# A change to a kernel

A Trainium2 kernel in Tile. Each change is traced through the code before it is run; then its result is given, and at the end why.

## The inputs

From the reference program:

~~~python
D_MODEL = 1024
BATCH = 1
SEQ = 1024
DEPTH = 2
MEM_LEN = 256
EPS = 1e-6
GLA_HEADS = 4
GLA_DV = 96
GLA_DK = 48
GLA_QK = GLA_HEADS * GLA_DK
GLA_WIDTH = GLA_HEADS * GLA_DV
GLA_GATE_RANK = 16
GLA_TAU = 16.0
GLA_CHUNK = 64
CONV_WIDTH = 256
CONV_K = 3
MLA_HEADS = 6
MLA_NOPE = 64
MLA_ROPE = 32
MLA_V = 64
MLA_Q_RANK = 256
MLA_KV_RANK = 256
MLA_WIDTH = MLA_HEADS * MLA_V
ROPE_BASE = 10000.0
Q_BLOCK = 128
D_MIX = GLA_WIDTH + CONV_WIDTH + MLA_WIDTH
MEM_HEADS = 4
MEM_HEAD_DIM = 128
MEM_INNER = MEM_HEADS * MEM_HEAD_DIM
IN_SPLITS = (GLA_QK, GLA_QK, GLA_WIDTH, GLA_GATE_RANK, GLA_WIDTH,
             CONV_WIDTH, CONV_WIDTH, CONV_WIDTH, CONV_WIDTH,
             MLA_Q_RANK, MLA_KV_RANK, MLA_ROPE, MLA_WIDTH)
IN_WIDTH = sum(IN_SPLITS)
kernel_name = 'hybrid_gla_shortconv_mla_memory_trunk'
_drawn_inputs = setup_inputs
def setup_inputs(seed: int = 0) -> dict:
    key = jax.random.key(seed)
    ks = jax.random.split(key, 24)
    f32 = jnp.float32
    def dense(k, fan_in, fan_out):
        return jax.random.normal(k, (DEPTH, fan_in, fan_out), f32) * (fan_in ** -0.5)
    def gain(k, n):
        return 1.0 + 0.02 * jax.random.normal(k, (DEPTH, n), f32)
    x = jax.random.normal(ks[0], (BATCH, SEQ, D_MODEL), f32)
    mem = jax.random.normal(ks[1], (BATCH, MEM_LEN, D_MODEL), f32)
    offset = jax.random.randint(ks[2], (BATCH, 1), 0, 1024, dtype=jnp.int32)
    positions = jnp.arange(SEQ, dtype=jnp.int32)[None, :] + offset
    return {
        'x': x,
        'mem': mem,
        'positions': positions,
        'norm_mix': gain(ks[3], D_MODEL),
        'w_in': dense(ks[4], D_MODEL, IN_WIDTH),
        'gla_w_gate': dense(ks[5], GLA_GATE_RANK, GLA_QK),
        'gla_b_gate': 0.02 * jax.random.normal(ks[6], (DEPTH, GLA_QK), f32),
        'gla_norm': gain(ks[7], GLA_DV),
        'conv_w': jax.random.normal(ks[8], (DEPTH, CONV_K, CONV_WIDTH), f32) * (CONV_K ** -0.5),
        'mla_q_norm': gain(ks[9], MLA_Q_RANK),
        'mla_w_uq': dense(ks[10], MLA_Q_RANK, MLA_HEADS * (MLA_NOPE + MLA_ROPE)),
        'mla_kv_norm': gain(ks[11], MLA_KV_RANK),
        'mla_w_ukv': dense(ks[12], MLA_KV_RANK, MLA_HEADS * (MLA_NOPE + MLA_V)),
        'w_out': dense(ks[13], D_MIX, D_MODEL),
        'norm_xattn': gain(ks[14], D_MODEL),
        'norm_mem': gain(ks[15], D_MODEL),
        'mem_wq': dense(ks[16], D_MODEL, MEM_INNER),
        'mem_wk': dense(ks[17], D_MODEL, MEM_INNER),
        'mem_wv': dense(ks[18], D_MODEL, MEM_INNER),
        'mem_wo': dense(ks[19], MEM_INNER, D_MODEL),
        'norm_final': 1.0 + 0.02 * jax.random.normal(ks[20], (D_MODEL,), f32),
    }
def setup_inputs(seed=0):
    import zlib
    import numpy as np
    out = dict(_drawn_inputs(seed))
    spreads = {}
    factors = {'gla_b_gate': 8.0,
     'gla_norm': 5.538,
     'mla_q_norm': 8.0,
     'mla_kv_norm': 8.0,
     'norm_xattn': 8.0,
     'norm_mem': 8.0,
     'norm_final': 2.95}
    for name, (base, spread) in spreads.items():
        noise = np.random.default_rng([zlib.crc32(name.encode()), seed]).standard_normal(out[name].shape)
        drawn = base * np.exp(spread * noise) if base else spread * noise
        out[name] = __import__('jax').numpy.asarray(drawn.astype(out[name].dtype))
    for name, factor in factors.items():
        out[name] = (out[name] * factor).astype(out[name].dtype)
    return out
~~~

## The kernel

This version passes the check below. Parts that the changes do not touch are left out, as marked.

~~~python
import math
from contextlib import ExitStack
import numpy as np
import concourse.bass as bass
import concourse.tile as tile
from concourse import mybir
from concourse._compat import with_exitstack
F32 = mybir.dt.float32
F32R = mybir.dt.float32r
I32 = mybir.dt.int32
U32 = mybir.dt.uint32
AF = mybir.ActivationFunctionType
ALU = mybir.AluOpType
AX = mybir.AxisListType
P = 128
D = 1024
S = 1024
NT = S // P
KT = D // P
DEPTH = 2
MEM = 256
EPS = 1e-6
DK = 48
DV = 96
CH = 64
NCHUNK = S // CH
TAU = 16.0
HEADS = 6
MHEADS = 4
SCALE = 1.0 / math.sqrt(96)
XSCALE = 1.0 / math.sqrt(128)
NWIN = 25
NEG = -1e30
def weave(*gens):
    live = [[g, n, 0.0] for g, n in gens]
    while live:
        for item in list(live):
            item[2] += item[1]
            while item[2] >= 1.0:
                item[2] -= 1.0
                try:
                    next(item[0])
                except StopIteration:
                    live.remove(item)
                    break
def chain(*gens):
    for g in gens:
        yield from g
def run(g):
    for _ in g:
        pass
BUFS = {"s": 64, "p": 9, "pt": 4, "tq": 1}
BANKS = {"mm": 2, "S": 3, "t": 2, "v": 1}
class Trunk:
    def __init__(self, ctx, tc, A, depth=DEPTH, dbg=None):
        self.tc = tc
        self.nc = tc.nc
        self.A = A
        self.depth = depth
        self.dbg = dbg or {}
        self.cp = ctx.enter_context(tc.tile_pool(name="cp", bufs=1))
        self.sp = ctx.enter_context(tc.tile_pool(name="sp", bufs=1))
        self.wp = ctx.enter_context(tc.tile_pool(name="wp", bufs=1))
        self.mp = ctx.enter_context(tc.tile_pool(name="mp", bufs=1))
        self.dp = ctx.enter_context(tc.tile_pool(name="dp", bufs=1, space=bass.MemoryType.DRAM))
        self.pp = ctx.enter_context(tc.tile_pool(name="pp", bufs=1, space=bass.MemoryType.PSUM))
    def g(self, name, dtype=F32, tag="s", shape=None):
        return self.sp.tile(shape or [P, 512], dtype, tag=tag, bufs=BUFS[tag], name=name)
    def g2(self, name, dtype=F32, tag="s"):
        return [self.g(f"{name}_{c}", dtype, tag) for c in range(2)]
    def parts(self, name):
        return self.g2(name + "_h", F32R), self.g2(name + "_l", F32R)
    def psum(self, tag, name, shape=None):
        return self.pp.tile(shape or [P, 512], F32, tag=tag, bufs=BANKS[tag], name=name)
    def small(self, name, n=4):
        return self.mp.tile([P, n], F32, tag="small", bufs=16, name=name)
    def wload(self, ap, shape, name, eng=None):
        nc = self.nc
        raw = self.wp.tile(shape, F32, tag="wr", bufs=2, name=name + "_r")
        hi = self.wp.tile(shape, F32R, tag="w", bufs=6, name=name + "_h")
        lo = self.wp.tile(shape, F32R, tag="w", bufs=6, name=name + "_l")
        nc.sync.dma_start(raw, ap)
        n = shape[1]
        nc.scalar.copy(hi, raw)
        step = max(1, n // 2)
        for a in range(0, n, step):
            b = slice(a, a + step)
            self.sub(eng or nc.gpsimd, lo[:, b], raw[:, b], hi[:, b])
        return hi, lo
    def wtile(self, ap, name, k=KT, eng=None):
        hi, lo = self.wload(ap.rearrange("p (k c) -> p k c", k=k), [P, k, ap.shape[1] // k], name, eng)
        return lambda kk: (hi[:, kk, :], lo[:, kk, :])
    def sub(self, eng, lo, src, hi):
        eng.tensor_tensor(lo, src, hi.bitcast(F32), op=ALU.subtract)
    def mul(self, eng, out, a, b):
        eng.tensor_tensor(out, a, b, op=ALU.mult)
    def split(self, hi, lo, src, g=None, eng=None):
        nc = self.nc
        eng = eng or nc.vector
        if g is None:
            nc.scalar.copy(hi, src)
            self.sub(eng, lo, src, hi)
        else:
            nc.scalar.activation(hi, src, AF.Copy, scale=g)
            nc.vector.scalar_tensor_tensor(lo, src, g, hi.bitcast(F32), op0=ALU.mult, op1=ALU.subtract)
    def setup(self):
        nc, A, cp = self.nc, self.A, self.cp
        nc.scalar.preload_act_table_set("natural_log_exp_and_others")
        self.ident = cp.tile([P, P], F32, name="ident")
        nc.sync.dma_start(self.ident, A["c_ident"])
        self.ones = cp.tile([P, P], F32, name="ones")
        nc.vector.memset(self.ones, 1.0)
        self.eps = cp.tile([P, 1], F32, name="eps")
        nc.vector.memset(self.eps, EPS)
        self.gains = cp.tile([P, A["gains"].shape[1]], F32, name="gains")
        nc.sync.dma_start(self.gains, A["gains"])
    def setup2(self):
        nc, A, cp = self.nc, self.A, self.cp
        self.tri = cp.tile([P, P], F32, name="tri")
        nc.sync.dma_start(self.tri, A["c_tri"])
        self.gmask = cp.tile([P, P], F32, name="gmask")
        nc.sync.dma_start(self.gmask, A["c_gmask"])
        self.cmask = cp.tile([P, 256], F32, name="cmask")
        nc.sync.dma_start(self.cmask, A["c_cmask"])
        self.dup = cp.tile([64, P], F32, name="dup")
        nc.sync.dma_start(self.dup, A["c_dup"])
        self.atb = []
        for i in range(2):
            a = cp.tile([P, 2 * P], F32, name=f"atb{i}")
            nc.gpsimd.memset(a, 0.0)
            self.atb.append(a)
        self.atn = 0
    def gain(self, l, what, i=0):
        off = GOFF[(l, what)] + i
        return self.gains[:, off : off + 1]
    def rope_args(self):
        nc, A, cp = self.nc, self.A, self.cp
        self.te = cp.tile([P, S], F32, name="te")
        self.to = cp.tile([P, S], F32, name="to")
        posi = self.g("posi", I32, "p")
        for c in range(2):
            nc.sync.dma_start(
                posi[64 * c : 64 * c + 64], A["positions"][:, c * 512 : c * 512 + 512].broadcast_to([64, 512])
            )
        e = nc.vector
        ang = self.g("ang", tag="p")
        nc.vector.tensor_copy(ang, posi)
        o = GOFF["rope"]
        invf, ca, cb, cc = (self.gains[:, o + i : o + i + 1] for i in range(4))
        e.tensor_scalar(ang, ang, invf, 1.0, op0=ALU.mult, op1=ALU.mult)
        n = self.g("ropen", tag="p")
        magic = 1.5 * 2.0**23
        for inv, pieces in RED:
            e.tensor_scalar(n, ang, inv, magic, op0=ALU.mult, op1=ALU.add)
            e.tensor_scalar(n, n, -magic, 1.0, op0=ALU.add, op1=ALU.mult)
            for c in pieces:
                e.scalar_tensor_tensor(ang, n, -c, ang, op0=ALU.mult, op1=ALU.add)
        nc.scalar.activation(n, ang, AF.Abs)
        e.tensor_scalar(ang, ang, cb, cc, op0=ALU.mult, op1=ALU.add)
        e.scalar_tensor_tensor(ang, n, ca, ang, op0=ALU.mult, op1=ALU.add)
        pi = float(np.float32(math.pi))
        if pi > math.pi:
            pi = float(np.nextafter(np.float32(pi), np.float32(0)))
        e.tensor_scalar(ang, ang, pi, -pi, op0=ALU.min, op1=ALU.max)
        e.memset(self.te[0:64], 1.0)
        e.memset(self.to[64:128], 1.0)
        self.ang = ang
    def rope_tables(self):
        nc = self.nc
        for c in range(2):
            cs = slice(c * 512, c * 512 + 512)
            src = self.ang[64 * c : 64 * c + 64]
            nc.scalar.activation(self.te[64:128, cs], src, AF.Sin)
            nc.scalar.activation(self.to[0:64, cs], src, AF.Sin)
        ins = nc.scalar.preload_act_table_set("natural_log_exp_and_others")
        self.tc.keep_in_program_order(ins)
    def rstd_half(self, acc, out, n, name, scale=None, tag="mm"):
        nc = self.nc
        ps = self.psum(tag, f"{name}_ms")
        nc.tensor.matmul(ps, self.ones, acc, start=True, stop=True)
        nc.scalar.activation(out, ps, AF.Ln, scale=1.0 / n, bias=self.eps)
        nc.scalar.activation(out, out, AF.Exp, scale=-0.5)
        if scale is not None:
            nc.vector.tensor_scalar(out, out, scale, None, op0=ALU.mult)
    def begin_stream(self, l, what):
        self.xn = []
        self.acc = None
        self.norm_of = (l, what)
    def absorb(self, m, ht, c, name, src=None, acc_eng=None):
        nc = self.nc
        l, what = self.norm_of
        if c == 0:
            self.xn.append(([None, None], [None, None]))
            if m == 0:
                self.acc = self.g2(f"{name}_acc", tag="p")
        for i, n in enumerate("hl"):
            self.xn[m][i][c] = self.g(f"{name}_x{m}_{n}{c}", F32R)
        xh, xl = self.xn[m]
        s = ht if src is None else src
        self.split(xh[c], xl[c], s, self.gain(l, what, m))
        if m == 0:
            nc.scalar.activation(self.acc[c], s, AF.Square)
        else:
            sq = self.g(f"{name}_sq{m}_{c}", tag="pt")
            nc.scalar.activation(sq, s, AF.Square)
            (acc_eng or nc.vector).tensor_tensor(self.acc[c], self.acc[c], sq, op=ALU.add)
        nc.sync.dma_start(self.hd[m][c], ht)
    def mm3(self, ps, a, b, first, last, **k):
        nc = self.nc
        nc.tensor.matmul(ps, a[0], b[0], start=first, stop=False, **k)
        nc.tensor.matmul(ps, a[0], b[1], start=False, stop=False, **k)
        nc.tensor.matmul(ps, a[1], b[0], start=False, stop=last, **k)
    def proj(self, ps, w, xs, c):
        n = len(xs)
        for k in range(n):
            xh, xl = xs[k]
            self.mm3(ps, w(k), (xh[c], xl[c]), k == 0, k == n - 1)
    def prelude(self):
        nc, A = self.nc, self.A
        self.hd = [[self.dp.tile([P, 512], F32, name=f"hd{m}_{c}") for c in range(2)] for m in range(KT)]
        xt = [None] * NT
        def load(c):
            for t in range(4 * c, 4 * c + 4):
                xt[t] = self.g2(f"x{t}")
                for f in range(2):
                    nc.sync.dma_start(xt[t][f], A["x"][t * P : (t + 1) * P, f * 512 : f * 512 + 512])
        load(0)
        self.first = [self.wtile(A["w_in"][0, i], f"win0_{i}") for i in range(3)]
        load(1)
        self.begin_stream(0, "mix")
        for c in range(2):
            for m in range(KT):
                ps = self.psum("t", f"xt{m}_{c}")
                for j in range(4):
                    src = xt[c * 4 + j][m // 4]
                    nc.tensor.transpose(
                        ps[:, j * P : (j + 1) * P], src[:, (m % 4) * P : (m % 4 + 1) * P], self.ident
                    )
                ht = self.g(f"h0_{m}_{c}", tag="pt")
                nc.vector.tensor_copy(ht, ps)
                self.absorb(m, ht, c, "h0", src=ps, acc_eng=nc.gpsimd)
    def mem_prelude(self):
        nc, A = self.nc, self.A
        self.memd = [self.dp.tile([P, 2, MEM], F32, name=f"memd{g}") for g in range(4)]
        ms = []
        for t in range(2):
            s = self.g2(f"mem{t}")
            r = self.small(f"memr{t}", 2)
            for f in range(2):
                nc.sync.dma_start(s[f], A["mem"][t * P : (t + 1) * P, f * 512 : f * 512 + 512])
                sq = self.g(f"memsq{t}_{f}", tag="pt")
                nc.scalar.activation(sq, s[f], AF.Square, accum_out=r[:, f : f + 1])
            nc.vector.tensor_tensor(r[:, 0:1], r[:, 0:1], r[:, 1:2], op=ALU.add)
# ... lines 254 to 259 left out
        for g in range(4):
            ps = self.psum("t", f"memt_{g}")
            for j in range(2):
                k = 2 * g + j
                for t in range(2):
# ... lines 265 to 267 left out
                    )
            mt = self.g(f"memT{g}", tag="pt")
            nc.vector.tensor_copy(mt, ps)
            nc.sync.dma_start(self.memd[g].rearrange("p k c -> p (k c)"), mt)
            yield
    def win(self, l, i, name, dst, tags=("mm", "mm")):
        w = self.first[i] if l == 0 and i < 3 else self.wtile(self.A["w_in"][l, i], f"win{l}_{i}")
        for c in range(2):
            ps = self.psum(tags[c], f"{name}_ps{c}")
            self.proj(ps, w, self.x1, c)
            self.nc.vector.tensor_tensor(dst(c), ps, self.R[c], op=ALU.mult)
            yield
    def silu(self, g, name):
        nc = self.nc
        tmp = self.g(name, tag="pt")
        nc.scalar.activation(tmp, g, AF.Exp, scale=-1.0)
        nc.vector.tensor_scalar(tmp, tmp, 1.0, 1.0, op0=ALU.add, op1=ALU.mult)
        nc.vector.reciprocal(tmp, tmp)
        self.mul(nc.gpsimd, g, g, tmp)
    def gate(self, l, i, dram, name):
        gs = []
        def dst(c):
            gs.append(self.g(f"{name}_{c}", tag="pt"))
            return gs[-1]
        n = 0
        for _ in self.win(l, i, name, dst):
            self.silu(gs[n], f"{name}s_{n}")
            self.nc.sync.dma_start(dram[n], gs[n])
            n += 1
            yield
    def in_q(self, l, p, tags=("mm", "mm")):
        self.gq[p] = self.g2(f"gq{l}_{p}")
        yield from self.win(l, 5 * p, f"gq{l}_{p}", lambda c: self.gq[p][c], tags)
    def in_k(self, l, p, tags=("mm", "mm")):
        self.gk[p] = self.g2(f"gk{l}_{p}")
        yield from self.win(l, 5 * p + 1, f"gk{l}_{p}", lambda c: self.gk[p][c], tags)
    def in_v(self, l, f, tags=("mm", "mm")):
        self.vf[f] = self.g2(f"vf{l}_{f}")
        yield from self.win(l, 2 + f, f"gv{l}_{f}", lambda c: self.vf[f][c], tags)
    def v_tokens(self, l):
        nc = self.nc
        for t in range(NT):
            ps = self.psum("t", f"gvt{l}_{t}")
            for f in range(3):
                nc.tensor.transpose(
                    ps[:, f * P : (f + 1) * P], self.vf[f][t // 4][:, (t % 4) * P : (t % 4 + 1) * P], self.ident
                )
            self.gv[t] = self.g(f"gv{l}_{t}", shape=[P, 384])
            nc.scalar.copy(self.gv[t], ps[:, :384])
            if t % 2 == 1:
                yield
    def gla_front(self, l, p):
        nc = self.nc
        bias = self.gain(l, "gbias", p)
        dec = self.mp.tile([P, NCHUNK], F32, tag="dec", bufs=2, name=f"dec{l}_{p}")
# ... lines 323 to 351 left out
    def gla_start(self, l):
        nc = self.nc
        self.dec = [None, None]
        self.wg = self.g(f"wg{l}", shape=[16, 2, P])
        nc.sync.dma_start(self.wg, self.A["w_gate"][l])
        self.glr = self.g2(f"glr{l}")
        for c in range(2):
            nc.vector.tensor_copy(self.glr[c][0:16], self.gq[0][c][0:16])
        self.kr = self.g2(f"kr{l}")
        for c in range(2):
            for dst, (q, r) in enumerate(((0, 64), (1, 0), (1, 0), (0, 64))):
                nc.sync.dma_start(self.kr[c][dst * 16 : dst * 16 + 16], self.gq[q][c][r : r + 16])
    def gla_body(self, l, p):
        nc = self.nc
        q, k, dec = self.gq[p], self.gk[p], self.dec[p]
        Q = None
        st = None
        for t in range(NT):
# ... lines 370 to 402 left out
            for n in range(2):
# ... lines 404 to 408 left out
                Qn = self.mp.tile([P, DV], F32, tag="Q", bufs=3, name=f"Q{l}_{p}_{ci}")
# ... lines 410 to 413 left out
                Q = Qn
                st = self.mp.tile([P, DV], F32, tag="st", bufs=5, name=f"st{l}_{p}_{ci}")
# ... lines 416 to 473 left out
    def conv(self, l, j):
# ... lines 475 to 481 left out
        def dst(name):
            def f(c):
                tmp[c] = self.g(f"{name}{l}_{j}_{c}", tag="pt")
                return tmp[c]
            return f
# ... lines 487 to 512 left out
    def latent(self, l, what, base):
        nc = self.nc
        raw = [self.g2(f"{what}{l}_{i}") for i in range(2)]
        acc = self.g2(f"{what}acc{l}", tag="pt")
        for i in range(2):
            c = 0
            for _ in self.win(l, base + i, f"{what}{l}_{i}", lambda c: raw[i][c]):
                if i == 0:
                    nc.scalar.activation(acc[c], raw[i][c], AF.Square)
                else:
                    sq = self.g(f"{what}sq{l}_{c}", tag="pt")
                    nc.scalar.activation(sq, raw[i][c], AF.Square)
                    nc.vector.tensor_tensor(acc[c], acc[c], sq, op=ALU.add)
# ... lines 526 to 536 left out
    def krope(self, l):
        nc = self.nc
        for c in range(2):
# ... lines 540 to 543 left out
            nc.tensor.matmul(ps, self.dup, kr[0:64], start=True, stop=True)
            yh = self.g(f"yh{l}_{c}", F32R, "pt")
            yl = self.g(f"yl{l}_{c}", F32R, "pt")
            nc.scalar.activation(yh, ps, AF.Copy, scale=SCALE)
            nc.vector.scalar_tensor_tensor(yl, ps, SCALE, yh.bitcast(F32), op0=ALU.mult, op1=ALU.subtract)
# ... lines 549 to 551 left out
    def mla_w(self, l, i):
        hi, lo = self.wload(
            self.A["w_lat"][l, i].rearrange("p (k c) -> p k c", k=2), [P, 2, 384], f"wlat{l}_{i}"
        )
        return lambda k, a, b: (hi[:, k, a:b], lo[:, k, a:b])
    def mla_v(self, l):
# ... lines 558 to 560 left out
        for t in range(NT):
            ts = slice((t % 4) * P, (t % 4 + 1) * P)
            ps = self.psum("mm", f"Vps{l}_{t}")
            for k in range(2):
                a = tuple(x[t // 4][:, ts] for x in self.ckv[k])
# ... lines 566 to 569 left out
    def mla_k(self, l, p):
        nc = self.nc
        ks = [self.parts(f"k{l}_{2 * p + h}") for h in range(2)]
        for c in range(2):
            ps = self.psum("mm", f"kps{l}_{p}_{c}")
            self.proj(ps, lambda k: self.wkn(k, p * P, (p + 1) * P), self.ckv, c)
            for h in range(2):
# ... lines 577 to 587 left out
    def mla_q(self, l, h):
# ... lines 589 to 596 left out
        for c in range(2):
            cs = slice(c * 512, c * 512 + 512)
            ps = self.psum("mm", f"qps{l}_{h}_{c}")
            self.proj(ps, lambda k: w(k, j * P, (j + 1) * P), self.cq, c)
            tq = self.g(f"tq{l}_{h}_{c}", tag="tq")
            nc.vector.tensor_tensor(tq, ps, tab[:, cs], op=ALU.mult)
            self.split(qs[0][c], qs[1][c], tq, eng=nc.gpsimd)
            yield
    def mla_rows(self, l, h, ip):
# ... lines 606 to 639 left out
    def mla_tail(self, l, h, ip):
# ... lines 641 to 644 left out
        if hh == 0:
            self.av = self.psum("v" if ip % 2 == 0 else "mm", f"av{l}_{p}_{ip}")
        ac = hh * 256
        av = self.av[:, ac : ac + 256]
        own = slice(64 * hh, 64 * hh + 64)
        other = slice(64 - 64 * hh, 128 - 64 * hh)
        for g in range(nk // 2):
            ps = self.psum("t", f"pt{l}_{h}_{ip}_{g}")
            last = g == nk // 2 - 1
            for j in range(2):
                kt = 2 * g + j
                for qi in range(2):
# ... lines 657 to 662 left out
                    )
            pt = self.g(f"ph{l}_{h}_{ip}_{g}", tag="pt")
            for a, b in ((0, 512),) if not last else ((0, 256), (384, 512)):
                if (g + ip) % 2 == 0:
                    nc.scalar.copy(pt[:, a:b], ps[:, a:b])
                else:
                    nc.vector.tensor_copy(pt[:, a:b], ps[:, a:b])
            for j in range(2):
                kt = 2 * g + j
                q0 = P if (last and j == 1) else 0
                nc.tensor.matmul(
                    av[own if j == 0 else other, q0:256], self.V[kt][:, 64 * h : 64 * h + 64],
                    pt[:, j * 256 + q0 : j * 256 + 256],
                    start=(g == 0), stop=last, skip_group_check=True,
                )
            yield
        if hh == 0:
            self.tq = self.mp.tile([P, 256], F32, tag="avt", bufs=2, name=f"avt{l}_{p}_{ip}")
        tq = self.tq
        a = P if ip == 0 else 0
        if a:
            nc.scalar.copy(tq[own, :a], av[own, :a])
        nc.scalar.copy(tq[own, a:], av[other, a:])
        nc.vector.tensor_tensor(tq[own, a:], av[own, a:], tq[own, a:], op=ALU.add)
        if hh == 1:
            c, o = ip // 2, (ip % 2) * 256
            self.mul(nc.gpsimd, tq, tq, self.mgp[c][:, o : o + 256])
            mh, ml = self.mix[5 + p]
            self.split(mh[c][:, o : o + 256], ml[c][:, o : o + 256], tq, eng=nc.gpsimd)
    def mla_pair_begin(self, l, p):
        nc = self.nc
        self.mgp = self.g2(f"mgl{l}_{p}")
        for c in range(2):
            nc.sync.dma_start(self.mgp[c], self.mgd[p][c])
        self.mix[5 + p] = self.parts(f"mix{l}_{5 + p}")
    def mla_qk(self, l, p):
        yield from self.mla_k(l, p)
        for h in (2 * p, 2 * p + 1):
            yield from self.mla_q(l, h)
# ... lines 702 to 730 left out
    def res_in(self, m, name):
        hr = self.g2(f"{name}{m}", tag="p")
        for c in range(2):
            self.nc.sync.dma_start(hr[c], self.hd[m][c])
        return hr
    def out_tile(self, m, w, xs, name, tags):
        nc = self.nc
        hr = self.res_in(m, name + "r")
        for c in range(2):
            ps = self.psum(tags[c], f"{name}_ps{m}_{c}")
            self.proj(ps, w, xs, c)
            nc.vector.tensor_tensor(hr[c], ps, hr[c], op=ALU.add)
            self.absorb(m, hr[c], c, name)
            yield
    def out_proj(self, l):
        self.begin_stream(l, "xattn")
        for m in range(KT):
            w = self.wtile(self.A["w_out"][l, m], f"wout{l}_{m}")
            yield from self.out_tile(m, w, self.mix, f"op{l}", ("mm", "S"))
    def mem_kv(self, l):
        nc = self.nc
        ng = []
        for g in range(4):
            mt = self.g(f"memTl{l}_{g}", tag="pt", shape=[P, 2, MEM])
            nc.sync.dma_start(mt, self.memd[g])
            hi = self.g(f"mnh{l}_{g}", F32R, shape=[P, 2, MEM])
# ... lines 757 to 763 left out
        for h in range(MHEADS):
            w = self.wtile(self.A["w_mem"][l, h], f"wk{l}_{h}", eng=nc.vector)
            ps = self.psum("mm", f"mkps{l}_{h}")
            for k in range(KT):
                self.mm3(ps[:, :MEM], w(k), ng[k], k == 0, k == KT - 1)
# ... lines 769 to 771 left out
            yield
        pss = [self.psum("mm", f"mvps{l}_{t}") for t in range(2)]
        for g in range(4):
            w = self.wtile(self.A["w_mem"][l, 4 + g], f"wvm{l}_{g}", k=2, eng=nc.vector)
# ... lines 776 to 786 left out
    def x_q(self, l, h):
        nc = self.nc
        w = self.wtile(self.A["w_mem"][l, 8 + h], f"wq{l}_{h}")
        qs = self.parts(f"xq{l}_{h}")
        self.xq[h] = qs
        for c in range(2):
            ps = self.psum("mm", f"xqps{l}_{h}_{c}")
            self.proj(ps, w, self.x2, c)
            tq = self.g(f"xtq{l}_{h}_{c}", tag="tq")
            nc.vector.tensor_tensor(tq, ps, self.R[c], op=ALU.mult)
            self.split(qs[0][c], qs[1][c], tq, eng=nc.gpsimd)
            yield
    def x_rows(self, l, h, c, tp):
# ... lines 800 to 818 left out
    def x_tail(self, l, h, c, tp):
        nc = self.nc
        pr = self.prob.pop((h, c, tp))
        pt = self.psum("t", f"xpt{l}_{h}_{c}_{tp}")
        for kt in range(2):
            for j in range(2):
                nc.tensor.transpose(
                    pt[:, kt * 256 + j * P : kt * 256 + j * P + P], pr[:, j, kt * P : (kt + 1) * P], self.ident
                )
        ph = self.g(f"xph{l}_{h}_{c}_{tp}", F32R, "pt")
        pl = self.g(f"xpl{l}_{h}_{c}_{tp}", F32R, "pt")
        self.split(ph, pl, pt)
        if tp == 0:
            self.av = self.psum("v", f"xav{l}_{h}_{c}")
# ... lines 833 to 858 left out
    def x_out(self, l):
        self.begin_stream(l + 1, "mix")
        for m in range(KT):
            if m % 2 == 0:
                hi, lo = self.wload(
                    self.A["w_mem"][l, 12 + m // 2].rearrange("p (k c) -> p k c", k=8), [P, 8, P], f"wo{l}_{m}"
                )
            w = lambda k: (hi[:, (m % 2) * 4 + k, :], lo[:, (m % 2) * 4 + k, :])
            yield from self.out_tile(m, w, self.ot, f"xo{l}", ("mm", "S"))
    def x_final(self, l, out):
        nc = self.nc
# ... lines 870 to 891 left out
        for t in range(NT):
# ... lines 893 to 896 left out
            for nh in range(2):
                ps = self.psum(("mm", "S")[nh], f"fps{t}_{nh}")
                for j in range(4):
                    nc.tensor.matmul(
# ... lines 901 to 907 left out
                nc.vector.tensor_copy(b, ps)
                sq = self.g(f"fsq{t}_{nh}", tag="pt")
                nc.scalar.activation(sq, b, AF.Square, accum_out=r[:, nh : nh + 1])
                hb.append(b)
# ... lines 912 to 918 left out
    def dump(self, key):
        if key in self.dbg:
            for m in range(KT):
                for c in range(2):
                    self.nc.sync.dma_start(
                        self.dbg[key][m * P : (m + 1) * P, c * 512 : c * 512 + 512], self.hd[m][c]
                    )
    def dram(self, name, n, shape):
        return [self.dp.tile(shape, F32, name=f"{name}{i}") for i in range(n)]
    def go(self, out):
        tc = self.tc
        self.mgd = [self.dram(f"mgd{i}_", 2, [P, 512]) for i in range(3)]
        self.ggd = [self.dram(f"ggd{i}_", 2, [P, 512]) for i in range(3)]
        self.god = self.dram("god", NT, [P, 384])
        self.yd = [self.dram(f"yd{i}_", 2, [P, 512]) for i in range(2)]
        self.setup()
        self.prelude()
        self.setup2()
        self.layers(out)
    def layers(self, out):
        for l in range(self.depth):
# ... lines 940 to 947 left out
            self.gv = [None] * NT
            head = [self.in_q(l, 0, ("mm", "S")), self.in_k(l, 0, ("mm", "S")), self.in_v(l, 0, ("S", "v"))]
            weave(*((g, 1) for g in head))
            run(self.in_q(l, 1))
# ... lines 952 to 997 left out
def tile_trunk(ctx: ExitStack, tc: tile.TileContext, A, out, depth=DEPTH, dbg=None):
    Trunk(ctx, tc, A, depth, dbg).go(out)
def _gain_layout():
    off, n = {}, 0
    for l in range(DEPTH):
        for what, k in (
            ("mix", 8), ("xattn", 8), ("mem", 8), ("cq", 2), ("ckv", 2),
            ("conv", 6), ("gbias", 2), ("gqs", 2), ("gnorm", 3),
        ):
            off[(l, what)] = n
            n += k
    off["rope"] = n
    n += 4
    return off, n
GOFF, NGAIN = _gain_layout()
def _reduction():
    def pieces(c, bits, count):
        out = []
        for i in range(count - 1):
            e = math.floor(math.log2(c)) - bits + 1
            p = math.floor(c / 2.0**e) * 2.0**e
            out.append(p)
            c -= p
        out.append(float(np.float32(c)))
        return out
# ... lines 1023 to 1029 left out
RED = _reduction()
# ... lines 1031 to 1040 left out
    slots = {("gq", 0): o["glr"], ("gq", 1): o["kr"][:16], ("gq", 2): o["kr"][16:]}
    tiles = []
# ... lines 1043 to 1058 left out
def _take(w, cols):
    cols = np.asarray(cols)
    out = np.zeros((w.shape[0], len(cols)), w.dtype)
    out[:, cols >= 0] = w[:, cols[cols >= 0]]
    return out
def _ktile(w):
    k, n = w.shape
    return w.reshape(k // P, P, n).transpose(1, 0, 2).reshape(P, -1)
def layout(i):
    f = lambda n: np.asarray(i[n])
    tiles = _columns()
# ... lines 1070 to 1119 left out
        def put(what, cols):
            o = GOFF[(l, what)]
            g[:, o : o + cols.shape[1]] = cols
# ... lines 1123 to 1149 left out
    same = (t[:, None] // CH == t[None, :] // CH) & (t[:, None] <= t[None, :])
# ... lines 1151 to 1159 left out
def kernel(**inputs):
# ... lines 1161 to 1164 left out
    for name, v in layout(inputs).items():
        arrays[f"in_{name}"] = v
        A[name] = nc.dram_tensor(f"in_{name}", v.shape, mybir.dt.from_np(v.dtype), kind="ExternalInput").ap()
    out = nc.dram_tensor("out_0", (S, D), F32, kind="ExternalOutput").ap()
# ... lines 1169 to 1173 left out
~~~

## The check

Each version is built for the chip and then run in the instruction-level simulator with its race detector on. The run must end, and the outputs must be finite and agree with the reference within bounds. A version can fail by a data race, a semaphore race, a deadlock, NaN or inf, wrong values, a read of memory that it has not written, or a refusal by the build. The simulator fills memory that was never written with NaN and refuses most reads of bytes that still belong to an earlier tile. Tile gives a tile its slot at its first write; tiles of one tag take their slots in the order in which the code first writes them, while other ready work may be reordered; a deadlock over slots is found when the kernel is built.

## Change 1, to the kernel above

~~~diff
--- before.py
+++ after.py
@@ -50,7 +50,7 @@
     for _ in g:
         pass
 BUFS = {"s": 64, "p": 9, "pt": 4, "tq": 1}
-BANKS = {"mm": 2, "S": 3, "t": 2, "v": 1}
+BANKS = {"mm": 1, "S": 4, "t": 2, "v": 1}
 class Trunk:
     def __init__(self, ctx, tc, A, depth=DEPTH, dbg=None):
         self.tc = tc
~~~

### Trace

1. The diff has one hunk, in `BANKS`. `"mm"` goes from 2 slots to 1 and `"S"` from 3 to 4; `"t"` stays 2 and `"v"` stays 1. `psum()` passes these as `bufs`. No shape, index or instruction changes.

2. Is there still room? Every tile comes from `shape or [P, 512]` in F32, which is 512 × 4 = 2048 bytes per partition. The Trainium skill's PSUM page gives 8 banks of 2 KiB per partition. Before: 2+3+2+1 = 8. After: 1+4+2+1 = 8. The pool fits exactly.

3. What does the fourth S slot alter? `in_q(l, 0, ("mm","S"))`, `in_v(..., ("S","v"))`, `out_tile` and the final `("mm","S")[nh]` take slots in order, and one more slot only relaxes a wait. The S users in the left-out parts cannot be seen, but more slots add no dependency. That half of the edit is harmless.

4. Now the mm users that hold one tile at a time. `win` takes `ps` for c=0, runs `proj` over 8 k-tiles, then reads it with `tensor_tensor(dst(c), ps, self.R[c], ...)`; c=1 asks for a slot after that. With one slot, the c=1 first write waits for that read, which depends only on earlier work. `x_q` and `mla_q` have the same form. `rstd_half` takes one tile, and its last reader is the Ln activation. In `out_tile` c=0 uses mm and c=1 uses S. These run more serially and still end.

5. Which code holds two mm tiles at once? `mem_kv` does: `pss = [self.psum("mm", f"mvps{l}_{t}") for t in range(2)]`, followed by `for g in range(4): w = self.wtile(self.A["w_mem"][l, 4 + g], f"wvm{l}_{g}", k=2, eng=nc.vector)`. The body, lines 776 to 786, is left out. What the printed lines fix: both tiles are named before the g loop, each weight tile carries k=2 of the KT = 8 contraction tiles, and 4 × 2 = 8. So a full sum needs all four g, and the two sums for token tiles t=0 and t=1 span the same loop.

6. Run by hand with one slot. At g=0, `mvps_0` is first written and takes the only mm slot, holding a partial sum over 2 of 8 k-tiles. Then `mvps_1` needs its first write with the g=0 weights. Its slot is free only after the last accessor of `mvps_0`, its evacuation, which needs g=1, 2 and 3 accumulated. With two slots each tile had its own, which is how the earlier version got through.

7. Could reordering rescue it, by running all of `mvps_0`'s matmuls for g=1..3 ahead of the first write of `mvps_1`? Those need the later weights. `wload` takes `hi` and `lo` from tag "w" with `bufs=6`, two per g: g=0, 1, 2 fill six slots. The g=3 `hi` needs one of these six slots, each of which is released only after its tile's last reader. Those readers include the matmuls into `mvps_1` at the same g, since both token tiles multiply the same value weights. Those matmuls wait for the mm slot, held by `mvps_0`, which waits for g=3. The cycle is closed: mm slot → `mvps_0` finish → w slot for g=3 → `mvps_1` at g=0 → mm slot. Other users of tag "w" can only make it tighter.

8. Other places, briefly. `mla_tail` takes `self.av` from "mm" when ip is odd and keeps it from hh=0 until the adds at hh=1. A `kps` or `qps` tile from `mla_qk` woven in between would have to wait for it; the order is in `mla`, left out, so nothing is concluded there. Lines of `krope`, `mla_v` and `x_final` that are printed hold one mm tile at a time.

9. Could it show as a race or wrong data instead? Tile adds the wait for a slot, so `mvps_1` is not written over a live `mvps_0`; a slot cycle is found when the kernel is built.

10. Weighing: the bank sum fits and the S half is safe. `mem_kv` needs two live mm accumulators where one slot exists, and the six w slots block the only reordering that would help. The remaining doubt lies in unseen lines 776 to 786, though the k=2 split leaves little freedom. The forecast is a deadlock over slots, reported at the build.

Verdict before the run: it deadlocks (chance of passing: 4 in 100).

### Result

The version deadlocked.

~~~text
DeadlockException: Deadlock detected!
Tile wvm0_3_h_5743 (needed by I-5746, InstTensorCopy from kernel.py::84) is waiting for a slot of tag 'w' of pool 'wp' (bufs=6); all of that tag's slots are held by wvm0_0_h_5686, wvm0_0_l_5687, wvm0_1_h_5705, wvm0_1_l_5706, wvm0_2_h_5724, wvm0_2_l_5725.
Tile wq0_1_r_5870 (needed by I-5873, InstDMACopy from kernel.py::82) is waiting for a slot of tag 'wr' of pool 'wp' (bufs=2); all of that tag's slots are held by wq0_0_r_5769, wvm0_3_r_5742.
Tile mvps0_1_5684 (needed by I-5698, InstMatmult from kernel.py::210) is waiting for a slot of tag 'mm' of pool 'pp' (bufs=1); all of that tag's slots are held by mvps0_0_5683.
If the tiles on a line above must be live at the same time, raise bufs= for their tag or give some of them another tag.
  line 1169, in kernel: with tile.TileContext(nc, schedule_with_timeline_sim=True) as tc:
~~~

## Trying a fix

Steps 5 to 7 found it. The `mm` line shows `mvps0_1` waiting at I-5698 behind `mvps0_0`; the `w` line shows `wvm0_3_h` refused by six tiles of `wvm0_0` to `wvm0_2`. The second accumulator needs its own bank, and the change put one in `S`.

~~~diff
--- before.py
+++ after.py
@@ -771,5 +771,5 @@
             self.mk.append((mk[:, 0], mk[:, 1]))
             yield
-        pss = [self.psum("mm", f"mvps{l}_{t}") for t in range(2)]
+        pss = [self.psum(("mm", "S")[t], f"mvps{l}_{t}") for t in range(2)]
         for g in range(4):
             w = self.wtile(self.A["w_mem"][l, 4 + g], f"wvm{l}_{g}", k=2, eng=nc.vector)
~~~

With `mvps0_1` in `S`, both sums can take each weight tile, so the `w` slots free in turn. Banks still total 8, and other `S` users keep three slots. A cycle through `S` in unseen lines is possible. `mla_tail` also holds an `mm` tile; layer 0's attention likely got past the scheduler, because every earlier `mm` tile must have been placed before `mvps0_1` headed the queue. Chance of passing: 88 in 100.

The patched version passed the check.

The run confirms that the build now ends and the values agree; the patched version was not run on a chip. It cures the fault: while both sums are open, each has its own bank. The second sum now takes its turn among the `S` tiles. It gives up the spare `S` slot while `mvps0_1` is live. Tag `v` could be another home, but its single slot is untested here. The forecast's remark on layer 0's attention rests on call order in left-out lines.

## Why change 1 failed

A tile waits for a free slot of its tag and keeps the slot until its last accessor; the wait for a slot shows in the message, and the first-write allocation comes from the check's own description. Before the change, two "mm" slots let both accumulators of `mem_kv` be open across the loop, so each weight tile could be read by both and then released.

On a chip. The build stops while the instructions are being ordered, so no program exists and nothing reaches a chip.

The trace in hindsight. Steps 5 to 7 decided it, and they hold. Step 7 assumed from unprinted lines that "both token tiles multiply the same value weights"; the weight tiles that the message shows held agree with that. Step 10's doubt about the unseen loop body is settled in favour of the cycle. Step 8 lists `krope` among code that holds one mm tile, but its printed lines do not show the tag of `ps`. Its open question on `mla_tail` is not the reported fault: the message names no `av` tile. Tiles of one tag take slots in code order, so any "mm" tile written before `mvps0_0` had already taken and freed the one slot; the order of those calls is not printed. The patched version leaves that `av` in "mm" and passes, so the odd `ip` case closes no cycle in this program.

To carry over. When a tag's slot count is cut, look for any place where more tiles of that tag must be live at once than it has slots, such as several accumulators that are filled across the trips of one loop. Also count the slots of the loop's other tags: where the blocked tile must read every trip's operands and those tags cannot hold them all, reordering cannot save it.
